# A change to a kernel

A Trainium2 kernel in Tile for eight cores. Each change is traced through the code before it is run; then its result is given, and at the end why.

## The inputs

From the reference program:

~~~python
D_MODEL = 1024
BATCH = 1
SEQ = 512
DEPTH = 1
S5_GROUPS = 16
S5_GROUP_DIM = 16
S5_WIDTH = S5_GROUPS * S5_GROUP_DIM
S5_STATE = 64
S5_DT_MIN = 1e-3
S5_DT_MAX = 1e-1
MLSTM_HEADS = 4
MLSTM_HEAD_DIM = 96
MLSTM_WIDTH = MLSTM_HEADS * MLSTM_HEAD_DIM
MLSTM_CHUNK = 128
CONV_WIDTH = 4
FOX_HEADS = 6
FOX_HEAD_DIM = 64
FOX_WIDTH = FOX_HEADS * FOX_HEAD_DIM
FOX_BLOCK = 128
N_BRANCHES = 3
FFN_HIDDEN = -(-8 * D_MODEL // (3 * 256)) * 256
EPS = 1e-6
IN_SIZES = (S5_WIDTH,
            MLSTM_WIDTH,
            MLSTM_WIDTH,
            MLSTM_WIDTH,
            MLSTM_HEADS,
            MLSTM_HEADS,
            FOX_WIDTH,
            FOX_WIDTH,
            FOX_WIDTH,
            FOX_HEADS,
            N_BRANCHES * D_MODEL)
N_IN = S5_WIDTH + 3 * MLSTM_WIDTH + 2 * MLSTM_HEADS + 3 * FOX_WIDTH + FOX_HEADS + N_BRANCHES * D_MODEL
kernel_name = 'hybrid_s5_mlstm_fox_adaln'
~~~

The reference program's inputs, by name, type and shape, before any split over the cores:

~~~text
x: bfloat16 [1, 512, 1024]
c: bfloat16 [1, 1024]
mod_w: bfloat16 [1, 1024, 6144]
mod_b: bfloat16 [1, 6144]
norm1_g: bfloat16 [1, 1024]
norm2_g: bfloat16 [1, 1024]
w_in: bfloat16 [1, 1024, 5646]
b_in: bfloat16 [1, 5646]
s5_a_re: bfloat16 [1, 16, 64]
s5_a_im: bfloat16 [1, 16, 64]
s5_log_dt: bfloat16 [1, 16]
s5_b_re: bfloat16 [1, 16, 64, 16]
s5_b_im: bfloat16 [1, 16, 64, 16]
s5_c_re: bfloat16 [1, 16, 16, 64]
s5_c_im: bfloat16 [1, 16, 16, 64]
s5_d: bfloat16 [1, 256]
s5_w_glu: bfloat16 [1, 256, 256]
mlstm_conv_w: bfloat16 [1, 4, 384]
mlstm_conv_b: bfloat16 [1, 384]
mlstm_wq: bfloat16 [1, 4, 96, 96]
mlstm_wk: bfloat16 [1, 4, 96, 96]
mlstm_norm_g: bfloat16 [1, 384]
w_up_s5: bfloat16 [1, 256, 1024]
w_up_mlstm: bfloat16 [1, 384, 1024]
w_up_fox: bfloat16 [1, 384, 1024]
w_out: bfloat16 [1, 1024, 1024]
ffn_w1: bfloat16 [1, 1024, 2816]
ffn_w3: bfloat16 [1, 1024, 2816]
ffn_w2: bfloat16 [1, 2816, 1024]
final_g: bfloat16 [1024]
~~~

## The kernel

This version passes the check below. Parts that the changes do not touch are left out, as marked.

~~~python
import math
import concourse.bass as bass
from concourse import mybir
from concourse.masks import make_identity
BF = mybir.dt.bfloat16
F32 = mybir.dt.float32
ALU = mybir.AluOpType
ACT = mybir.ActivationFunctionType
AX = mybir.AxisListType
G8 = [list(range(8))]
C8 = ("core_a", "core_b", "hbm")
EPS = 1e-6
NWARM = 7
O_QK, O_V, O_O, O_I, O_F = 256, 640, 1024, 1408, 1412
O_FQ, O_FF, O_G = 1416, 2568, 2574
NEG = -1.0e30
def input_shard_spec():
    return {
        "c": (None, C8),
        "mod_w": (None, C8, None),
        "w_up_s5": (None, None, C8),
        "w_up_mlstm": (None, None, C8),
# ... lines 23 to 36 left out
def kernel(tc, ins, outs):
    nc = tc.nc
    V, A, P, T, S = nc.vector, nc.scalar, nc.gpsimd, nc.tensor, nc.sync
# ... lines 40 to 46 left out
    def sb(shape, dt=F32, name=None, tag=None, bufs=1):
        cnt[0] += 1
        return pool.tile(shape, dt, name=f"{name}_{cnt[0]}", tag=tag or (f"a_{name}" if in_arm[0] else f"{name}_{cnt[0]}"), bufs=bufs)
    def ps(name="ps", tag="ps"):
        cnt[0] += 1
        return pp.tile([128, 512], F32, tag=tag, name=f"{name}_{cnt[0]}", bufs=5 if tag == "ps" else 3)
    def psb(name="psb"):
        cnt[0] += 1
        return pp.tile([128, 1024], BF, tag="ps", name=f"{name}_{cnt[0]}", bufs=5)
    def mm(o, l, r, start, stop):
        T.matmul(o, lhsT=l, rhs=r, start=start, stop=stop)
# ... lines 58 to 91 left out
    WHY = "the arm is only entered for these ranks"
    S.dma_start(out=cT[:], in_=ins["c"][0, :, None])
    S.dma_start(out=mw[:, 0:2048], in_=ins["mod_w"][0, :, 0:2048])
    for g in range(2):
        S.dma_start(out=cvL[64 * g:64 * g + 64, 2:3], in_=ins["s5_log_dt"][0:1, g:g + 1].broadcast_to([64, 1]))
    S.dma_start(out=cvL[:, 1:2], in_=ins["s5_a_im"][0].rearrange("g n -> (g n)")[:, None])
    S.dma_start(out=cvL[:, 0:1], in_=ins["s5_a_re"][0].rearrange("g n -> (g n)")[:, None])
# ... lines 99 to 102 left out
    def loads_rows():
        S.dma_start(out=rowsB[6:7, 0:32], in_=b_in[:, bass.ds(pid * 32, 32)])
        S.dma_start(out=rowsB[7:8, 0:32], in_=ins["s5_d"][:, :])
        S.dma_start(out=rowsB[0:3, :], in_=b_in[0, O_G:O_G + 3072].rearrange("(g n) -> g n", g=3)[:, bass.ds(pid * 128, 128)])
    def loads_mlstm(pm):
# ... lines 108 to 116 left out
        for i in range(1, 3):
            S.dma_start(out=wh[:, :, 96 * i:96 * i + 96], in_=w_in[:, :, bass.ds(pm * 96 + O_QK + 384 * i, 96)])
        S.dma_start(out=ngb[:], in_=ins["mlstm_norm_g"][0:1, bass.ds(pm * 96, 96)].broadcast_to([128, 96]))
        loads_rest()
    def loads_fox(pf, h2):
        for i in range(3):
            S.dma_start(out=wh[:, :, 128 * i:128 * i + 64], in_=w_in[:, :, bass.ds(pf * 64 + (O_FQ + 384 * i - 256), 64)])
            S.dma_start(out=wh[:, :, 128 * i + 64:128 * i + 128], in_=w_in[:, :, bass.ds(h2 * 64 + (O_FQ + 384 * i), 64)])
            if i == 0:
                S.dma_start(out=wif[:, :, 0:6], in_=w_in[:, :, O_FF:O_FF + 6])
                S.dma_start(out=brow[:, 0:1158], in_=b_in[:, O_FQ:O_G])
        loads_rows()
        loads_rest()
    def loads_rest():
# ... lines 131 to 152 left out
        for c in range(4):
            S.dma_start(out=fgb[32 * c:32 * c + 32, :], in_=ins["final_g"][None, 256 * c:256 * c + 256].broadcast_to([32, 256]))
    onesf = sb([128, 128], F32, "onesf")
    V.memset(onesf[:], 1.0)
    pre = sb([128, 1], F32, "pre")
    A.activation(pre[:], onesf[:, 0:1], ACT.Tanh)
    ident = sb([128, 128], BF, "ident")
    make_identity(nc, ident[:])
    onesb = sb([128, 128], BF, "onesb")
    V.memset(onesb[:], 1.0)
    mstrip = sb([128, 640], BF, "mstrip")
    V.memset(mstrip[:, 0:512], 0.0)
# ... lines 165 to 175 left out
    NA = 138
    Lc = sb([128, NA], F32, "Lc")
    P.iota(Lc[:, 0:5], pattern=[[1, 5]], base=0, channel_multiplier=0, allow_small_or_imprecise_dtypes=True)
    P.iota(Lc[:, 5:9], pattern=[[-1, 4]], base=3, channel_multiplier=0, allow_small_or_imprecise_dtypes=True)
    P.memset(Lc[:, 9:10], 0.5)
    P.iota(Lc[:, 10:138], pattern=[[1, 128]], base=0, channel_multiplier=0, allow_small_or_imprecise_dtypes=True)
    identf = sb([128, 128], F32, "identf")
    V.tensor_copy(identf[:], ident[:])
    R4 = sb([32, 4, 32], F32, "R4")
    V.tensor_copy(R4[:], identf[0:32, None, 0:32].broadcast_to([32, 4, 32]))
    bb = sb([128, 2, 32], F32, "bb")
    P.memset(bb[:], 0.0)
# ... lines 188 to 198 left out
    with nc.allow_low_precision("a 0/1 matrix"):
        V.tensor_reduce(out=E16[:], in_=ident[:].rearrange("p (r q) -> p q r", q=16), axis=AX.X, op=ALU.add)
    V.tensor_reduce(out=E32[:], in_=identf[:].rearrange("p (c q) -> p q c", q=32), axis=AX.X, op=ALU.add)
    E = sb([128, 2, 32], BF, "E")
# ... lines 203 to 205 left out
    G = sb([128, 4, 32], F32, "G")
    V.tensor_copy(G[:], E32[:, None, :].broadcast_to([128, 4, 32]))
    cc_ = sb([128, 1], F32, "cc")
    A.activation(cc_[:], cT[:], ACT.Tanh, scale=0.5)
    cfs = sb([128, 1], F32, "cfs")
    V.scalar_tensor_tensor(out=cfs[:], in0=cc_[:], scalar=1.0, in1=cT[:], op0=ALU.add, op1=ALU.mult)
    cf = sb([128, 2], BF, "cf")
    V.tensor_scalar(out=cf[:, 0:1], in0=cfs[:], scalar1=0.5, scalar2=None, op0=ALU.mult)
    V.scalar_tensor_tensor(out=cf[:, 1:2], in0=cfs[:], scalar=0.5, in1=cf[:, 0:1], op0=ALU.mult, op1=ALU.subtract)
    modc = sb([128, 48], F32, "modc")
    msa = sb([128, 16], F32, "msa")
    msb = sb([128, 32], F32, "msb")
    mra = sb([128, 8, 16], F32, "mra")
    mrb = sb([128, 8, 32], F32, "mrb")
    def mod_local(lo, hi, ms):
        n = hi - lo
        mp = ps("modps")
        for j in range(n):
            mm(mp[:, 2 * j:2 * j + 2], mw[:, 128 * (lo + j):128 * (lo + j) + 128], cf[:], True, True)
        V.tensor_reduce(out=ms[:], in_=mp[:, 0:2 * n].rearrange("p (n two) -> p n two", two=2), axis=AX.X, op=ALU.add)
    def mod_sum(lo, hi, mr):
        V.tensor_reduce(out=modc[:, lo:hi], in_=mr[:].rearrange("p r f -> p f r"), axis=AX.X, op=ALU.add)
        V.tensor_tensor(out=modc[:, lo:hi], in0=modc[:, lo:hi], in1=cvA[:, lo:hi], op=ALU.add)
    MAGIC = 1.5 * 2 ** 23
    dt_ = sb([128, 1], F32, "dt")
# ... lines 231 to 242 left out
    def turns(a, k, e):
        e.tensor_scalar(out=k, in0=a, scalar1=MAGIC, scalar2=None, op0=ALU.add)
        e.tensor_scalar(out=k, in0=k, scalar1=-MAGIC, scalar2=None, op0=ALU.add)
        e.tensor_tensor(out=a, in0=a, in1=k, op=ALU.subtract)
    V.tensor_tensor(out=xa[:], in0=cvS[:, 0:1], in1=dt_[:], op=ALU.mult)
    A.activation(mg[:], Lc[:, 0:10], ACT.Exp, scale=xa[:])
    A.activation(thx[:], xa[:], ACT.Tanh, scale=0.5)
    V.tensor_scalar(out=th_[:, 0:1], in0=cvS[:, 1:2], scalar1=dt_[:], scalar2=1 / (2 * math.pi), op0=ALU.mult, op1=ALU.mult)
    V.tensor_tensor(out=rden[:], in0=cvS[:, 0:1], in1=cvS[:, 0:1], op=ALU.mult)
    turns(th_[:, 0:1], kq1[:], V)
    mod_local(0, 16, msa)
    V.tensor_scalar(out=th_[:, 1:2], in0=th_[:, 0:1], scalar1=4.0, scalar2=None, op0=ALU.mult)
    turns(th_[:, 1:2], kq1[:], V)
    V.tensor_scalar(out=kq1[:], in0=cvS[:, 1:2], scalar1=cvS[:, 1:2], scalar2=rden[:], op0=ALU.mult, op1=ALU.add)
# ... lines 257 to 274 left out
    def norm1_consts():
        tp = psb("rowsAT")
        T.transpose(tp[:, 0:56], rowsA[0:56, :], ident[0:56, 0:56])
        V.tensor_copy(cvA[:], tp[:, 0:56])
        mod_sum(0, 16, mra)
        V.scalar_tensor_tensor(out=s1[:], in0=modc[:, 8:16], scalar=1.0, in1=cvA[:, 48:56], op0=ALU.add, op1=ALU.mult)
        V.tensor_copy(sh1[:, 0, :], modc[:, 0:8])
        V.tensor_tensor(out=sh1[:, 1, :], in0=modc[:, 0:8], in1=sh1[:, 0, :], op=ALU.subtract)
    for tb in range(4):
        A.activation(sqj[:], xt[:, tb, :], ACT.Square, accum_out=ssq[:, tb:tb + 1])
        tp = psb("xTp")
        for k in range(8):
            T.transpose(tp[:, 128 * k:128 * k + 128], xt[:, tb, 128 * k:128 * k + 128], ident[:])
        V.tensor_copy(xT[:, :, 128 * tb:128 * tb + 128], tp[:].rearrange("p (k t) -> p k t", k=8))
        if tb == 1:
# ... lines 290 to 292 left out
    for i in range(NWARM):
        mm(wu[:], ident[:], mw[:, 512 * (i % 4):512 * (i % 4) + 512], True, True)
    P.tensor_scalar(out=var[:], in0=ssq[:], scalar1=1.0 / 1024, scalar2=EPS, op0=ALU.mult, op1=ALU.add)
    P.tensor_tensor(out=rst[:], in0=var[:], in1=mhalf[:], op=ALU.pow)
    def bcast_cols(col, rows_=128, n=4):
        dg = sb([128, 4, 128], F32, "dg", "s_dg", 2)
        V.tensor_tensor(out=dg[:, 0:n, :], in0=identf[:, None, :].broadcast_to([128, n, 128]),
                        in1=col[:, :, None].broadcast_to([128, n, 128]), op=ALU.mult)
        bp = ps("bp")
        mm(bp[0:rows_, 0:128 * n], onesf[:, 0:rows_], dg[:, 0:n, :].rearrange("p t s -> p (t s)"), True, True)
        return bp
    rb1 = sb([128, 512], F32, "rb1")
    whs = sb([128, 8, 96], BF, "whs")
# ... lines 306 to 308 left out
    def make_rb1():
        bp = bcast_cols(rst[:])
        A.copy(rb1[:], bp[:])
    def xs_act():
        for k in (6, 7):
            A.activation(xs[:, k, :], xT[:, k, :], ACT.Copy, scale=s1[:, k:k + 1])
    def xs_dve(lo=0, hi=6):
        for k in range(lo, hi):
            V.tensor_scalar(out=xs[:, k, :], in0=xT[:, k, :], scalar1=s1[:, k:k + 1], scalar2=None, op0=ALU.mult)
    def rows_b():
        tp = psb("rowsBT")
        T.transpose(tp[:, 0:32], rowsB[:], ident[0:32, 0:32])
        V.tensor_copy(cv[:], tp[:, 0:32])
    def row_bias(o, n, nm):
        rp = ps("rp")
        for k in range(8):
            mm(rp[:, 0:n], sh1[:, 0, k:k + 1].broadcast_to([128, 128]), wh[:, k, o:o + n], k == 0, False)
        mm(rp[:, 0:n], onesb[0:1, :], browc[:, o:o + n], False, True)
        rw = sb([128, n], F32, nm)
        def out():
            V.tensor_copy(rw[:], rp[:, 0:n])
            return rw
        return out
    pw = sb([128, 2, 9], F32, "pw")
    Q = sb([128, 2, 5, 32], F32, "Q")
    X = sb([128, 2, 4, 32], BF, "X")
# ... lines 335 to 338 left out
    def bl(ap, n):
        return ap[:, :, None].broadcast_to([128, n, 32])
    def bf_(ap, n):
        return ap[:, None, :].broadcast_to([128, n, 32])
    def cmul(n, pr, pi, br, bi, outr, outi, nm, neg_i=False):
        ta = sb([128, n, 32], F32, "ta" + nm)
        tb_ = sb([128, n, 32], F32, "tb" + nm)
        P.tensor_tensor(out=ta[:], in0=bl(pr, n), in1=bf_(br, n), op=ALU.mult)
        P.tensor_tensor(out=tb_[:], in0=bl(pi, n), in1=bf_(bi, n), op=ALU.mult)
        P.tensor_tensor(out=outr, in0=ta[:], in1=tb_[:], op=ALU.subtract)
        P.tensor_tensor(out=ta[:], in0=bl(pr, n), in1=bf_(bi, n), op=ALU.mult)
        P.tensor_tensor(out=tb_[:], in0=bl(pi, n), in1=bf_(br, n), op=ALU.mult)
        P.tensor_tensor(out=ta[:] if neg_i else outi, in0=ta[:], in1=tb_[:], op=ALU.add)
        if neg_i:
            P.tensor_scalar(out=outi, in0=ta[:], scalar1=-1.0, scalar2=None, op0=ALU.mult)
    def s5_coef():
        P.tensor_tensor(out=pw[:], in0=sc[:, :, 0:9], in1=mg[:, None, 0:9].broadcast_to([128, 2, 9]), op=ALU.mult)
        sm = sb([128, 8], F32, "sm")
        are, aim, q_ = cvS[:, 0:1], cvS[:, 1:2], pw[:, 0, 1:2]
# ... lines 358 to 364 left out
        P.tensor_scalar(out=sm[:, 4:5], in0=q_, scalar1=are, scalar2=sm[:, 4:5], op0=ALU.mult, op1=ALU.subtract)
        P.tensor_tensor(out=sm[:, 3:5], in0=sm[:, 3:5], in1=rden[:].broadcast_to([128, 2]), op=ALU.mult)
        cr, ci = sm[:, 3:4], sm[:, 4:5]
        t1 = sb([128, 2, 16], F32, "t16a")
# ... lines 369 to 375 left out
    def s5_x():
        cmul(4, pw[:, 1, 5:9], pw[:, 0, 5:9], bb[:, 0, :], bb[:, 1, :], X[:, 0], X[:, 1], "x")
    def s5_ct():
        tp = psb("cTp")
        for i in range(2):
            T.transpose(tp[0:64, 32 * i:32 * i + 32], Cin[:, i, :], ident[0:32, 0:32])
        for g in range(2):
            V.tensor_copy(Ct[64 * g:64 * g + 64, :, 16 * g:16 * g + 16],
                          tp[0:64, 0:64].rearrange("p (i g q) -> p i g q", i=2, g=2)[:, :, g, :])
    dd = sb([32, 32], F32, "dd")
    def s5_q():
        cmul(5, pw[:, 1, 0:5], pw[:, 0, 0:5], Ct[:, 0, :], Ct[:, 1, :], Q[:, 0], Q[:, 1], "q", neg_i=True)
        for i in range(2):
            P.tensor_copy(Y1[:, i], Q[:, i, 1:5, :].rearrange("p l (g q) -> p g l q", g=2))
        P.tensor_scalar(out=dd[:], in0=identf[0:32, 0:32], scalar1=cv[0:32, 7:8], scalar2=None, op0=ALU.mult)
    def rbs_copy():
        for s in range(4):
            P.tensor_copy(rbs[32 * s:32 * s + 32, :], rb1[32 * s:32 * s + 32, :].rearrange("p (b s) -> p s b", s=4)[:, s, :])
    u4 = sb([128, 1], F32, "u4")
    def s5_mats():
        tp = psb("w1T")
        for i in range(2):
            T.transpose(tp[:, 128 * i:128 * i + 128], X[:, i].rearrange("p a b -> p (a b)"), ident[:])
        V.tensor_copy(W1[:].rearrange("p a b -> p (a b)"), tp[:, 0:256])
        kp = ps("kp")
        mm(kp[0:32, 0:128], bb[:, 0, :], Q[:, 0, 0:4, :].rearrange("p l q -> p (l q)"), True, False)
        mm(kp[0:32, 0:128], bb[:, 1, :], Q[:, 1, 0:4, :].rearrange("p l q -> p (l q)"), False, False)
        mm(kp[0:32, 0:32], identf[0:32, 0:32], dd[:], False, True)
        for s in range(4):
            V.tensor_copy(Tm[32 * s:32 * s + 32, :, s:4, :],
                          kp[0:32, 0:32 * (4 - s)].rearrange("p (l g q) -> p g l q", g=2, q=16))
    def s5_u_mm():
        up = ps("up")
        for s in range(4):
            for k in range(8):
                mm(up[32 * s:32 * s + 32, 0:128], ws5[:, k, :],
                   xs[:, k, :].rearrange("p (b s) -> p s b", s=4)[:, s, :], k == 0, k == 7)
        return up
    def s5_u_out(up):
# ... lines 415 to 418 left out
        V.tensor_tensor(out=ub[:], in0=ubp[0:32, 0:1], in1=cv[0:32, 6:7], op=ALU.add)
        mm(ubp[:, 1:2], R4[:].rearrange("p s c -> p (s c)"), ub[:], True, True)
        V.tensor_copy(u4[:], ubp[:, 1:2])
        U = sb([128, 128], BF, "U")
        uf = sb([128, 128], F32, "uf")
        V.tensor_tensor(out=uf[:], in0=up[:, 0:128], in1=rbs[:], op=ALU.mult)
        V.tensor_scalar(out=U[:], in0=uf[:], scalar1=u4[:], scalar2=None, op0=ALU.add)
        return U
    def s5_scan_a(U):
        vp = ps("vp")
        for i in range(2):
            mm(vp[:, 128 * i:128 * i + 128], W1[:, i, :], U[:], True, True)
        Cb = sc[:, 1:2, 10:138].broadcast_to([128, 2, 128])
        Sn = sc[:, 0, 10:138]
        v2 = vp[:, 0:256].rearrange("p (i b) -> p i b", i=2)
        r1 = sb([128, 2, 128], F32, "r1")
        r2 = sb([128, 2, 128], F32, "r2")
        V.tensor_tensor(out=r1[:], in0=v2, in1=Cb, op=ALU.mult)
        V.tensor_tensor(out=r2[:, 0, :], in0=vp[:, 128:256], in1=Sn, op=ALU.mult)
        V.scalar_tensor_tensor(out=r2[:, 1, :], in0=vp[:, 0:128], scalar=-1.0, in1=Sn, op0=ALU.mult, op1=ALU.mult)
        V.tensor_tensor(out=r1[:], in0=r1[:], in1=r2[:], op=ALU.add)
        return r1, r2
    def s5_scan_b(r1, r2):
        Cb = sc[:, 1:2, 10:138].broadcast_to([128, 2, 128])
        Sn = sc[:, 0, 10:138]
        st = sb([128, 2, 128], F32, "st")
        rho = mg[:, 4:5].broadcast_to([128, 128])
        for i in range(2):
            V.tensor_tensor_scan(out=st[:, i, :], data0=rho, data1=r1[:, i, :], initial=0.0, op0=ALU.mult, op1=ALU.add)
        V.tensor_tensor(out=r1[:], in0=st[:], in1=Cb, op=ALU.mult)
        V.scalar_tensor_tensor(out=r2[:, 0, :], in0=st[:, 1, :], scalar=-1.0, in1=Sn, op0=ALU.mult, op1=ALU.mult)
        V.tensor_tensor(out=r2[:, 1, :], in0=st[:, 0, :], in1=Sn, op=ALU.mult)
        Sb = sb([128, 2, 129], BF, "Sb")
        V.memset(Sb[:, :, 0:1], 0.0)
        V.tensor_tensor(out=Sb[:, :, 1:129], in0=r1[:], in1=r2[:], op=ALU.add)
        return Sb
    def s5_out(U, Sb):
        yp = ps("yp")
        mm(yp[:, 0:128], Tm[:].rearrange("p g l q -> p (g l q)"), U[:], True, False)
        mm(yp[:, 0:128], Y1[:, 0].rearrange("p g l q -> p (g l q)"), Sb[:, 0, 0:128], False, False)
        mm(yp[:, 0:128], Y1[:, 1].rearrange("p g l q -> p (g l q)"), Sb[:, 1, 0:128], False, True)
        ysq = sb([128, 128], F32, "ysq")
        A.activation(ysq[:], yp[:, 0:128], ACT.Square)
        V.tensor_scalar(out=ysq[:], in0=ysq[:], scalar1=0.044715, scalar2=1.0, op0=ALU.mult, op1=ALU.add)
        V.tensor_tensor(out=ysq[:], in0=ysq[:], in1=yp[:, 0:128], op=ALU.mult)
        yth = sb([128, 128], F32, "yth")
        A.activation(yth[:], ysq[:], ACT.Tanh, scale=math.sqrt(2 / math.pi))
        V.scalar_tensor_tensor(out=gy2[:], in0=yth[:], scalar=1.0, in1=yp[:, 0:128], op0=ALU.add, op1=ALU.mult)
# ... lines 467 to 470 left out
    def gate_bias():
        tp = psb("rowsNT")
        T.transpose(tp[:, 0:8], rowsN[:], ident[0:8, 0:8])
        V.tensor_copy(cvN[:], tp[:, 0:8])
        gb = ps("gb")
        for i in range(3):
            for k in range(8):
                mm(gb[:, i:i + 1], wg[:, k, i, :], sh1[:, 0, k:k + 1], k == 0, k == 7)
        V.tensor_tensor(out=gbh[:], in0=gb[:, 0:3], in1=cv[:, 0:3], op=ALU.add)
        V.tensor_scalar(out=gbh[:], in0=gbh[:], scalar1=0.5, scalar2=None, op0=ALU.mult)
    def gate_mm(i, lo=0, hi=8):
        if lo == 0:
            gps.append(ps("gp", "hold"))
        for k in range(lo, hi):
            mm(gps[i][:], wg[:, k, i, :], xs[:, k, :], k == 0, k == 7)
    def gate_out(i):
        gt = sb([128, 512], F32, "gtm", "s_gtm", 3)
        V.tensor_tensor(out=gt[:], in0=gps[i][:], in1=rb1[:], op=ALU.mult)
        A.activation(tg[:, i, :], gt[:], ACT.Tanh, bias=gbh[:, i:i + 1], scale=0.5)
    wgl = sb([128, 2, 2, 128], BF, "wgl")
    xmT = sb([128, 512], BF, "xmT")
    def up_prep():
        for g in range(2):
            for m in range(2):
                P.tensor_copy(wgl[:, g, m, :].rearrange("p (r q) -> p r q", q=16), wglu[:, g, :].rearrange("p (r m q) -> p m r q", m=2, q=16)[:, m])
        P.tensor_scalar(out=wus[:], in0=wus[:], scalar1=0.25, scalar2=None, op0=ALU.mult)
    def own_x():
        xmp = psb("xmp")
        for tb in range(4):
            T.transpose(xmp[:, 128 * tb:128 * tb + 128], xm[:, tb, :], ident[:])
        A.copy(xmT[:], xmp[:, 0:512])
    def cumsum(sp, nh):
        spc = sb([128, nh, 4], F32, "spc")
        V.memset(spc[:], 0.0)
        V.tensor_copy(spc[:, :, 1:2], sp[:, :, 0:1])
        V.tensor_tensor(out=spc[:, :, 2:3], in0=spc[:, :, 1:2], in1=sp[:, :, 1:2], op=ALU.add)
        V.tensor_tensor(out=spc[:, :, 3:4], in0=spc[:, :, 2:3], in1=sp[:, :, 2:3], op=ALU.add)
        cp = ps("cp")
        n = 4 * nh
        mm(cp[:, 0:n], triu[:], sp[:].rearrange("p h t -> p (h t)"), True, False)
        mm(cp[:, 0:n], onesf[:], spc[:].rearrange("p h t -> p (h t)"), False, True)
        cs = sb([128, nh, 4], F32, "cs")
        V.tensor_copy(cs[:].rearrange("p h t -> p (h t)"), cp[:, 0:n])
        return cs
    def pre_gates(o):
        rwf = row_bias(o, 2, "rwf")()
        fp = ps("fp")
        for tb in range(4):
            for k in range(8):
                mm(fp[:, 2 * tb:2 * tb + 2], xs[:, k, 128 * tb:128 * tb + 128], wh[:, k, o:o + 2], k == 0, k == 7)
        ff = sb([128, 2, 4], F32, "ff")
        return rwf, fp, ff
    def pre_gates_out(rwf, fp, ff):
        for h in range(2):
            V.tensor_tensor(out=ff[:, h, :], in0=fp[:, 0:8].rearrange("p (t h) -> p h t", h=2)[:, h, :], in1=rst[:], op=ALU.mult)
            V.tensor_scalar(out=ff[:, h, :], in0=ff[:, h, :], scalar1=rwf[:, h:h + 1], scalar2=None, op0=ALU.add)
    def mlstm():
# ... lines 528 to 530 left out
        V.memset(va[:, :, 96:97], 1.0)
        V.tensor_tensor(out=whs[:], in0=wh[:, :, 0:96], in1=s1[:, :, None].broadcast_to([128, 8, 96]), op=ALU.mult)
        zq = ps("zq", "hold")
        for k in range(8):
            mm(zq[0:96, :], whs[:, k, :], xT[:, k, :], k == 0, False)
        def w_lo(lo, hi):
            for k in range(lo, hi):
                V.scalar_tensor_tensor(out=wlo[:, k, :], in0=wh[:, k, 0:96], scalar=s1[:, k:k + 1], in1=whs[:, k, :], op0=ALU.mult, op1=ALU.subtract)
# ... lines 539 to 551 left out
        for t in range(4):
            P.tensor_scalar(out=dconv[0:96, t, :], in0=ident[0:96, 0:96], scalar1=cv[0:96, 9 + t:10 + t], scalar2=None, op0=ALU.mult)
        qb = sb([96, 1], F32, "qb")
        V.tensor_tensor(out=qb[:], in0=zb[0:96, 0:1], in1=cv[0:96, 8:9], op=ALU.add)
        zf = sb([96, 512], F32, "zf", "s_fs2", 3)
        V.tensor_tensor(out=zf[:], in0=zq[0:96, :], in1=rb1[0:96, :], op=ALU.mult)
# ... lines 558 to 560 left out
        tq = psb("tq")
        T.transpose(tq[0:96, 0:96], wq[:], ident[0:96, 0:96])
        T.transpose(tq[0:96, 96:192], wk[:], ident[0:96, 0:96])
        wqk = sb([96, 192], BF, "wqk")
        A.copy(wqk[:], tq[0:96, 0:192])
        pg = pre_gates(288)
        Bp = ps("Bp")
        mm(Bp[0:96, 0:96], wqk[:, 96:192], wqk[:, 0:96], True, True)
        V.scalar_tensor_tensor(out=xp[0:96, 1, 3:515], in0=zf[:], scalar=qb[:], in1=xp[0:96, 0, 3:515], op0=ALU.add, op1=ALU.subtract)
        pre_gates_out(*pg)
# ... lines 571 to 587 left out
        V.tensor_tensor(out=g[:], in0=ff[:, 0, :], in1=cs, op=ALU.add)
# ... lines 589 to 592 left out
        vof = sb([128, 4, 96], F32, "vof", "s_vof", 1)
        def vo_half(hf):
            vo = ps("vo")
            for t in range(2):
                tb = 2 * hf + t
                for k in range(8):
                    mm(vo[:, 192 * t:192 * t + 192], xs[:, k, 128 * tb:128 * tb + 128], wh[:, k, 96:288], k == 0, k == 7)
            return vo
        def vo_out(hf, vo, o):
            dst = vof if o else va
            for t in range(2):
                tb = 2 * hf + t
                V.scalar_tensor_tensor(out=dst[:, tb, 0:96], in0=vo[:, 192 * t + 96 * o:192 * t + 96 * o + 96], scalar=rst[:, tb:tb + 1],
                                       in1=rw[:, 96 * o:96 * o + 96], op0=ALU.mult, op1=ALU.add)
# ... lines 607 to 609 left out
        V.scalar_tensor_tensor(out=cxf[:], in0=cth[:], scalar=1.0, in1=cvp[0:96, :], op0=ALU.add, op1=ALU.mult)
        cx = sb([96, 2, 512], BF, "cx")
        A.copy(cx[:, 0, :], cxf[:])
        V.tensor_tensor(out=cx[:, 1, :], in0=cxf[:], in1=cx[:, 0, :], op=ALU.subtract)
        Mb = sb([128, 512], F32, "Mb", "s_cb", 2)
        V.tensor_tensor_scan(out=Mb[:], data0=zcol[:].broadcast_to([128, 512]), data1=gb[:], initial=0.0, op0=ALU.max, op1=ALU.max)
        rp = ps("rp")
        for n, (i, j) in enumerate(((0, 0), (1, 0), (0, 1))):
# ... lines 618 to 620 left out
        D = Df[:, 0:2048].rearrange("p (j t) -> p j t", j=4)
# ... lines 622 to 625 left out
        rr = sb([96, 2, 512], BF, "rr")
        A.copy(rr[:, 0, :], rp[0:96, :])
        V.tensor_tensor(out=rr[:, 1, :], in0=rp[0:96, :], in1=rr[:, 0, :], op=ALU.subtract)
        A.activation(Dd, dm[:], ACT.Exp, scale=-1.0)
# ... lines 630 to 633 left out
        for tb in range(4):
            mm(mp[:, tb:tb + 1], Mb[0:1, 128 * tb:128 * tb + 128], onesf[0:1, 0:1], True, True)
        fl = sb([128, 4], F32, "fl")
        V.tensor_tensor(out=fl[:], in0=cs, in1=mp[:, 0:4], op=ALU.subtract)
# ... lines 638 to 648 left out
        def s_block(i):
            sp_ = ps("sps")
            for j in range(i + 1):
                for n, (a, b) in enumerate(((0, 0), (1, 0), (0, 1))):
                    mm(sp_[:, 128 * j:128 * j + 128], rr[:, a, 128 * j:128 * j + 128], cx[:, b, 128 * i:128 * i + 128], n == 0, n == 2)
            V.tensor_tensor(out=pt[:, i, 0:i + 1, :], in0=sp_[:, 0:128 * (i + 1)].rearrange("p (j t) -> p j t", t=128),
                            in1=D[:, 0:i + 1, 128 * i:128 * i + 128], op=ALU.mult)
        def n_block(i):
            for j in range(i + 1):
                mm(n3[:, i, :], pt[:, i, j, :], va[:, j, :], j == 0, j == i)
            A.activation(sj[:], n3[:, i, 0:96], ACT.Square, accum_out=sq[:, i:i + 1])
        def norm():
            V.scalar_tensor_tensor(out=fl[:], in0=n3[:, :, 96], scalar=-1.0, in1=fl[:], op0=ALU.mult, op1=ALU.max)
            V.tensor_tensor(out=r[:], in0=n3[:, :, 96], in1=fl[:], op=ALU.max)
            V.reciprocal(r[:], r[:])
            V.tensor_tensor(out=c_[:], in0=r[:], in1=r[:], op=ALU.mult)
            V.tensor_tensor(out=c_[:], in0=c_[:], in1=sq[:], op=ALU.mult)
            V.tensor_scalar(out=c_[:], in0=c_[:], scalar1=1.0 / 96, scalar2=EPS, op0=ALU.mult, op1=ALU.add)
            P.tensor_tensor(out=c_[:], in0=c_[:], in1=mhalf[:], op=ALU.pow)
        def norm_b():
            V.scalar_tensor_tensor(out=c_[:], in0=c_[:], scalar=0.5, in1=r[:], op0=ALU.mult, op1=ALU.mult)
        def y_half(h):
            yp = psb("ypm")
            for i in (2 * h, 2 * h + 1):
                V.scalar_tensor_tensor(out=ys[:, i, :], in0=n3[:, i, 0:96], scalar=c_[:, i:i + 1], in1=go[:, i, :], op0=ALU.mult, op1=ALU.mult)
                T.transpose(yp[0:96, 128 * (i % 2):128 * (i % 2) + 128], ys[:, i, :], ident[:])
            A.copy(yt[0:96, 256 * h:256 * h + 256], yp[0:96, 0:256])
        rw = rwo()
        vo_out(0, vo0, 0)
# ... lines 678 to 696 left out
        U = s5_u_out(up)
# ... lines 698 to 713 left out
    def fox():
# ... lines 715 to 732 left out
        def qk_mm(i, zq):
            for k in range(8):
                mm(zq[:], wh[:, k, 128 * i:128 * i + 128], xs[:, k, :], k == 0, k == 7)
# ... lines 736 to 738 left out
        for i in range(2):
            for k in range(8):
                mm(zb[:, i:i + 1], wh[:, k, 128 * i:128 * i + 128], sh1[:, 0, k:k + 1], k == 0, False)
            mm(zb[:, i:i + 1], browc[:, 128 * i:128 * i + 128], onesb[0:1, 0:1], False, True)
        s5_coef()
        s5_x()
        qkb = sb([128, 2], F32, "qkb")
        V.tensor_scalar(out=qkb[:, 0:1], in0=zb[:, 0:1], scalar1=0.125, scalar2=None, op0=ALU.mult)
        V.tensor_copy(qkb[:, 1:2], zb[:, 1:2])
        qk = []
        def qk_out(i, zq):
            zf = sb([128, 512], F32, "fzf", "s_fs2", 3)
            V.tensor_tensor(out=zf[:], in0=zq[:], in1=rb1[:], op=ALU.mult)
            t = sb([128, 512], BF, "fqk", "s_fqk", 2)
            A.activation(t[:], zf[:], ACT.Identity, bias=qkb[:, i:i + 1], scale=0.125 if i == 0 else 1.0)
            qk.append(t)
        pg = pre_gates(384)
        pre_gates_out(*pg)
        sp = sb([128, 2, 4], F32, "sp")
        A.activation(sp[:], pg[2][:], ACT.Softplus, scale=-1.0)
        qk_out(0, zq0)
        qAB = sb([128, 2, 128], BF, "qAB")
        P.tensor_copy(qAB[64:128, 0, :], qk[0][64:128, bass.ds(par * 128, 128)])
        P.tensor_copy(qAB[64:128, 1, :], qk[0][64:128, bass.ds(384 - par * 128, 128)])
        zq1 = ps("zqk")
        qk_mm(1, zq1)
        cs = cumsum(sp, 2)
        rows_b()
        s5_ct()
        rbs_copy()
        s5_q()
        bps = [bcast_cols(cs[:, h, :]) for h in range(2)]
        qk_out(1, zq1)
        cbs = []
        for h in range(2):
            cb = sb([128, 512], F32, "cb", "s_cb", 2)
            A.copy(cb[:], bps[h][:])
            cbs.append(cb)
        ysb = sb([128, 4, 128], BF, "fys")
        V.memset(ysb[:], 0.0)
        units = [(0, 0), (1, 0), (1, 1), (2, 0), (3, 0), (3, 1)]
        st = {}
        def scores(i, h):
            n = 128 * (i + 1)
            sp = ps("fs")
            if h == 0:
                mm(sp[:, 0:n], qk[0][0:64, 128 * i:n], qk[1][0:64, 0:n], True, False)
                mm(sp[:, 128 * i:n], ident[:], maskn, False, True)
            else:
                mm(sp[:, 0:n], qAB[64:128, i // 2, :], qk[1][64:128, 0:n], True, False)
                mm(sp[:, 0:n], ident[:], mkA[:] if i == 1 else mkB[:], False, True)
            s2 = sb([128, 512], F32, "fs2", "s_fs2", 3)
            mx = sb([128, 1], F32, "fmx", "s_fmx", 6)
            V.tensor_tensor_reduce(out=s2[:, 0:n], in0=sp[:, 0:n], in1=cbs[h][:, 0:n], scale=1.0, scalar=-3.0e38,
                                   op0=ALU.add, op1=ALU.max, accum_out=mx[:])
            nm = sb([128, 1], F32, "fnm", "s_fnm", 6)
            V.tensor_scalar(out=nm[:], in0=mx[:], scalar1=-1.0, scalar2=None, op0=ALU.mult)
            pe = sb([128, 512], BF, "fpe", "s_fpe", 4)
            rs = sb([128, 1], F32, "frs", "s_frs", 6)
            A.activation(pe[:, 0:n], s2[:, 0:n], ACT.Exp, bias=nm[:], accum_out=rs[:])
            st[i, h] = (pe, rs)
        def weighted(i, h):
            n = 128 * (i + 1)
            pe, rs = st[i, h]
            tp = psb("fpt")
            for j in range(i + 1):
                T.transpose(tp[:, 128 * j:128 * j + 128], pe[:, 128 * j:128 * j + 128], ident[:])
            pT = sb([128, 512], BF, "fpT", "s_fpT", 2)
            A.copy(pT[:, 0:n], tp[:, 0:n])
            op = ps("fo")
            for j in range(i + 1):
                mm(op[:, 0:64], pT[:, 128 * j:128 * j + 128], va[:, j, 64 * h:64 * h + 64], j == 0, j == i)
            V.reciprocal(rs[:], rs[:])
            if h == 0:
                dst = ysb[:, i, 0:64]
            else:
                dst = ysb[:, bass.ds(par if i == 1 else 3 - par, 1), 64:128].rearrange("p o n -> p (o n)")
            V.tensor_scalar(out=dst, in0=op[:, 0:64], scalar1=rs[:], scalar2=None, op0=ALU.mult)
        def y_half(hf):
            yp = psb("ypf")
            for i in (2 * hf, 2 * hf + 1):
                T.transpose(yp[:, 128 * (i % 2):128 * (i % 2) + 128], ysb[:, i, :], ident[:])
            A.copy(yt[:, 256 * hf:256 * hf + 256], yp[:, 0:256])
        scores(*units[0])
        scores(*units[1])
        rwo = row_bias(256, 128, "rwv")
        va = sb([128, 4, 128], BF, "fva")
        vps = []
        for hf in range(2):
            vp = ps("fv")
            for t in range(2):
                tb = 2 * hf + t
                for k in range(8):
                    mm(vp[:, 128 * t:128 * t + 128], xs[:, k, 128 * tb:128 * tb + 128], wh[:, k, 256:384], k == 0, k == 7)
            vps.append(vp)
            if hf == 0:
                rw = rwo()
            for t in range(2):
                tb = 2 * hf + t
                V.scalar_tensor_tensor(out=va[:, tb, :], in0=vp[:, 128 * t:128 * t + 128], scalar=rst[:, tb:tb + 1], in1=rw[:], op0=ALU.mult, op1=ALU.add)
        scores(*units[2])
        gate_mm(0, 0, 4)
        weighted(*units[0])
        scores(*units[3])
        gate_mm(0, 4, 8)
        weighted(*units[1])
        scores(*units[4])
        gate_mm(1, 0, 4)
        weighted(*units[2])
        scores(*units[5])
        gate_mm(1, 4, 8)
        up_prep()
        y_half(0)
        up = s5_u_mm()
        weighted(*units[3])
        mod_local(16, 48, msb)
        gate_bias()
        weighted(*units[4])
        U = s5_u_out(up)
        weighted(*units[5])
        s5_mats()
        y_half(1)
        sa = s5_scan_a(U)
        gate_mm(2)
        Sb = s5_scan_b(*sa)
        gate_out(0)
        s5_out(U, Sb)
        own_x()
        gate_out(1)
        gate_out(2)
    in_arm[0] = True
    with tc.If(pid < 4) as cmp:
        mlstm()
        gps.clear()
    with cmp.Else():
        fox()
        gps.clear()
    in_arm[0] = False
    NS = 16
    ya = sb([128, 2, 8, 256], BF, "ya", "yabuf")
    ysr = sb([128, 8, 128], BF, "ysr")
    ma = sb([128, 2, 8, 256], BF, "ma", "xtbuf")
    xa1 = sb([128, 2, 8, 256], BF, "xa1", "hTbuf")
    ssr = sb([128, 2, 8, 2], F32, "ssr")
    rsv = sb([128, 4, 1024], BF, "rsv")
    of = sb([128, 2, 8, 256], BF, "of", "mwbuf")
    AG = "R p f -> S p R f"
    HB = [(0, 128), (128, 128), (256, 96)]
    with tc.collective(replica_groups=G8, shared_outs=[mrb[:], ysr[:], ya[:], ma[:], xa1[:], ssr[:], rsv[:], of[:]], sems=NS) as cc:
        sem = iter(cc.sems)
        def gather(dst, src, pat=AG, **kw):
            sm_ = next(sem)
            cc.remote_dma_broadcast_einops(dst, src, remote_sem=sm_, repeat=pat, **kw)
            return sm_
        def arrived(sm_, dst):
            cc.wait_inc(sm_, 16, acquire=[dst])
        m_b = gather(mrb[:], msb[:])
        m_y = [gather(ya[:, h], yt[:, 256 * h:256 * h + 256]) for h in range(2)]
        arrived(m_b, mrb[:])
        md = modc[:, 16:48]
        P.tensor_tensor(out=md, in0=mrb[:, 0], in1=cvA[:, 16:48], op=ALU.add)
        for r in range(1, 8):
            P.tensor_tensor(out=md, in0=md, in1=mrb[:, r], op=ALU.add)
        g1h = sb([128, 1], F32, "g1h")
        P.tensor_scalar(out=g1h[:], in0=modc[:, bass.ds(pid + 16, 1)], scalar1=0.5, scalar2=None, op0=ALU.mult)
        s2c = sb([128, 8], F32, "s2c")
        P.tensor_scalar(out=s2c[:], in0=modc[:, 32:40], scalar1=1.0, scalar2=None, op0=ALU.add)
        P.tensor_tensor(out=s2c[:], in0=s2c[:], in1=cvN[:], op=ALU.mult)
        sh2 = sb([128, 8], BF, "sh2")
        P.tensor_copy(sh2[:], modc[:, 24:32])
        m_s = gather(ysr[:], gy2[:], "R (a p) b -> S (R p) a b", sizes={"p": 16})
        arrived(m_y[0], ya[:, 0])
        arrived(m_y[1], ya[:, 1])
        arrived(m_s, ysr[:])
        yo = sb([128, 2, 512], BF, "yo")
        mgd = sb([128, 512], BF, "mgd")
        m_m = []
        mts = []
        def up_heads(h):
            a12 = ps("a12")
            for r in range(4):
                mm(a12[:, 0:256], wum[:, r, :], ya[0:96, h, r, :], r == 0, r == 3)
            for r in range(4):
                mm(a12[:, 256:512], wuf[:, r, :], ya[:, h, 4 + r, :], r == 0, r == 3)
            return a12
        def up_heads_out(h, a12):
            hs = slice(256 * h, 256 * h + 256)
            mt = sb([128, 512], F32, "mt", "s_gtm", 3)
            for i in range(2):
                V.scalar_tensor_tensor(out=mt[:, 256 * i:256 * i + 256], in0=tg[:, 1 + i, hs], scalar=1.0, in1=a12[:, 256 * i:256 * i + 256], op0=ALU.add, op1=ALU.mult)
            V.tensor_tensor(out=mt[:, 0:256], in0=mt[:, 0:256], in1=mt[:, 256:512], op=ALU.add)
            mts.append(mt)
        fb = sb([128, 6], F32, "fb")
        V.memset(fb[:], 0.0)
        def ffn_bias():
            bp = ps("ffb")
            for wi, w in enumerate((w1, w3)):
                for b, (o, n) in enumerate(HB):
                    for k in range(8):
                        mm(bp[0:n, 3 * wi + b:3 * wi + b + 1], w[:, k, o:o + n], sh2[:, k:k + 1], k == 0, k == 7)
            V.tensor_copy(fb[:, 0:2], bp[:, 0:2])
            V.tensor_copy(fb[:, 3:5], bp[:, 3:5])
            V.tensor_copy(fb[0:96, 2:3], bp[0:96, 2:3])
            V.tensor_copy(fb[0:96, 5:6], bp[0:96, 5:6])
        def scale_w(w, e, lo, hi):
            for k in range(lo, hi):
                if e is A:
                    A.activation(w[:, k, :], w[:, k, :], ACT.Copy, scale=s2c[:, k:k + 1])
                else:
                    V.tensor_scalar(out=w[:, k, :], in0=w[:, k, :], scalar1=s2c[:, k:k + 1], scalar2=None, op0=ALU.mult)
        g2b = sb([128, 1024], BF, "g2b")
        def make_g2b():
            for hf in range(2):
                dg = sb([128, 4, 128], BF, "dgb", "dgb", 2)
                V.tensor_tensor(out=dg[:], in0=ident[:, None, :].broadcast_to([128, 4, 128]),
                                in1=modc[:, 40 + 4 * hf:44 + 4 * hf, None].broadcast_to([128, 4, 128]), op=ALU.mult)
                bp = ps("g2p")
                mm(bp[:], onesb[:], dg[:].rearrange("p t s -> p (t s)"), True, True)
                A.copy(g2b[:, 512 * hf:512 * hf + 512], bp[:])
        def scale_w2(i):
            n = 128 if i < 2 else 96
            V.tensor_tensor(out=w2[0:n, i, :], in0=w2[0:n, i, :], in1=g2b[0:n, :], op=ALU.mult)
        a12 = up_heads(0)
        up_heads_out(0, a12)
        for m in range(2):
            gp = ps("glu")
            for g in range(2):
                mm(gp[:], wgl[:, g, m, :], ysr[:, 4 * g:4 * g + 4, :].rearrange("p a b -> p (a b)"), g == 0, g == 1)
            gt = sb([128, 512], BF, "gt", "gt", 2)
            A.activation(gt[:], gp[:], ACT.Tanh, scale=0.25)
            V.scalar_tensor_tensor(out=yo[:, m, :].rearrange("p (b t) -> p t b", t=4), in0=gt[:].rearrange("p (t b) -> p t b", t=4),
                                   scalar=1.0, in1=ysr[:, 4 * m:4 * m + 4, :], op0=ALU.add, op1=ALU.mult)
        pre2 = sb([128, 1], F32, "pre2")
        A.activation(pre2[:], zcol[:], ACT.Silu)
        a12 = up_heads(1)
        for h in range(2):
            hs = slice(256 * h, 256 * h + 256)
            a0 = ps("a0")
            for g in range(2):
                mm(a0[:, 0:256], wus[:, g, :], yo[:, g, hs], g == 0, g == 1)
            if h == 1:
                up_heads_out(1, a12)
            mt = sb([128, 512], F32, "mt", "s_gtm", 3)
            V.scalar_tensor_tensor(out=mt[:, 0:256], in0=tg[:, 0, hs], scalar=1.0, in1=a0[:, 0:256], op0=ALU.add, op1=ALU.mult)
            V.tensor_tensor(out=mgd[:, hs], in0=mts[h][:, 0:256], in1=mt[:, 0:256], op=ALU.add)
            m_m.append(gather(ma[:, h], mgd[:, hs]))
        ffn_bias()
        x1 = sb([128, 512], BF, "x1")
        ss1 = sb([128, 4], F32, "ss1")
        m_x, m_q = [], []
        def w_out(h):
            hs = slice(256 * h, 256 * h + 256)
            arrived(m_m[h], ma[:, h])
            xp1 = ps("x1p")
            for r in range(8):
                mm(xp1[:, 0:256], wo[:, r, :], ma[:, h, r, :], r == 0, r == 7)
            for t in range(2):
                V.scalar_tensor_tensor(out=x1[:, 256 * h + 128 * t:256 * h + 128 * t + 128].rearrange("p (r q) -> p r q", q=16),
                                       in0=xp1[:, 0:256].rearrange("p (r t q) -> p r t q", t=2, q=16)[:, :, t, :], scalar=g1h[:],
                                       in1=xmT[:, hs].rearrange("p (r t q) -> p r t q", t=2, q=16)[:, :, t, :], op0=ALU.mult, op1=ALU.add)
            m_x.append(gather(xa1[:, h], x1[:, hs]))
        def x1_sq(h):
            hs = slice(256 * h, 256 * h + 256)
            sq1 = sb([128, 256], BF, "sq1", "sq1", 2)
            A.activation(sq1[:], x1[:, hs], ACT.Square)
            sp1 = ps("sq1p")
            for t in range(2):
                mm(sp1[:, t:t + 1], sq1[:, 128 * t:128 * t + 128], onesb[:, 0:1], True, True)
            V.tensor_copy(ss1[:, 2 * h:2 * h + 2], sp1[:, 0:2])
            m_q.append(gather(ssr[:, h], ss1[:, 2 * h:2 * h + 2]))
        scale_w(w1, V, 0, 4)
        scale_w(w3, A, 0, 4)
        w_out(0)
        scale_w(w1, V, 4, 8)
        w_out(1)
        x1_sq(0)
        scale_w(w3, A, 4, 6)
        scale_w(w3, V, 6, 8)
        x1_sq(1)
        hid = sb([128, 3, 512], BF, "hid", "s_D")
        part = sb([128, 4, 1024], BF, "part", "yabuf")
        m_r = []
        xs_ = []
        r2s, rbs2, x1ms = [], [], []
        def ffn_pre(h):
            arrived(m_x[h], xa1[:, h])
            arrived(m_q[h], ssr[:, h])
            r2 = sb([128, 2], F32, "r2c", "r2c", 2)
            V.tensor_reduce(out=r2[:], in_=ssr[:, h].rearrange("p r f -> p f r"), axis=AX.X, op=ALU.add)
            V.tensor_scalar(out=r2[:], in0=r2[:], scalar1=1.0 / 1024, scalar2=EPS, op0=ALU.mult, op1=ALU.add)
            P.tensor_tensor(out=r2[:], in0=r2[:], in1=mhalf[:, 0:2], op=ALU.pow)
            rb = sb([128, 256], F32, "rb", "rb", 2)
            x1m = sb([128, 8, 32], BF, "x1m", "x1m", 2)
            P.tensor_copy(x1m[:].rearrange("p k (t q) -> p k t q", t=2),
                          xa1[:, h].rearrange("p k (t r q) -> p k t r q", t=2, q=16)[:, :, :, bass.ds(pid, 1), :].rearrange("p k t o q -> p k t (o q)"))
            r2s.append(r2)
            rbs2.append(rb)
            x1ms.append(x1m)
        def ffn_rb(h):
            bp = bcast_cols(r2s[h][:], 128, 2)
            A.copy(rbs2[h][:], bp[:, 0:256])
        def ffn_up(h):
            hs = slice(256 * h, 256 * h + 256)
            rb, x1m = rbs2[h], x1ms[h]
            for b, (o, n) in enumerate(HB):
                p1 = ps("f1")
                p3 = ps("f3", "hold")
                for k in range(8):
                    mm(p1[0:n, 0:256], w1[:, k, o:o + n], xa1[:, h, k, :], k == 0, k == 7)
                for k in range(8):
                    mm(p3[0:n, 0:256], w3[:, k, o:o + n], xa1[:, h, k, :], k == 0, k == 7)
                if h == 0 and b == 0:
                    ffn_rb(0)
                    ffn_pre(1)
                if h == 0 and b == 1:
                    ffn_rb(1)
                    scale_w2(2)
                a1_ = sb([128, 512], F32, "fa1", "s_gtm", 3)
                V.tensor_tensor(out=a1_[0:n, 0:256], in0=p1[0:n, 0:256], in1=rb[0:n, :], op=ALU.mult)
                sl = sb([128, 256], BF, "fsl", "fsl", 2)
                A.activation(sl[0:n, :], a1_[0:n, 0:256], ACT.Silu, bias=fb[0:n, b:b + 1])
                V.tensor_tensor(out=a1_[0:n, 256:512], in0=p3[0:n, 0:256], in1=rb[0:n, :], op=ALU.mult)
                V.scalar_tensor_tensor(out=hid[0:n, b, hs], in0=a1_[0:n, 256:512], scalar=fb[0:n, 3 + b:4 + b], in1=sl[0:n, :], op0=ALU.add, op1=ALU.mult)
            xs = ps("xs", "hold")
            for c in range(4):
                for kk in range(2):
                    mm(xs[32 * c:32 * c + 32, 128 * kk:128 * kk + 128], x1m[:, 2 * c + kk, :], ident[:], kk == 0, False)
            xs_.append(xs)
        def ffn_down(h):
            for t in range(2):
                tb = 2 * h + t
                for hf in range(2):
                    dp = ps("dn")
                    for b, (o, n) in enumerate(HB):
                        mm(dp[:], hid[0:n, b, 128 * tb:128 * tb + 128], w2[0:n, b, 512 * hf:512 * hf + 512], b == 0, b == 2)
                    if hf == 0:
                        A.copy(part[:, tb, 0:512], dp[:])
                    else:
                        V.tensor_copy(part[:, tb, 512:1024], dp[:])
                sm_ = next(sem)
                cc.remote_dma_broadcast_einops(rsv[:, tb, :], part[:, tb, :], remote_sem=sm_,
                                               rearrange="R (S q) f -> S (R q) f", sizes={"q": 16})
                m_r.append(sm_)
        def final_norm(h):
            xs = xs_[h]
            for t in range(2):
                tb = 2 * h + t
                arrived(m_r[tb], rsv[:, tb, :])
                for c in range(4):
                    mm(xs[32 * c:32 * c + 32, 0:256], E[:, t, :], rsv[:, tb, 256 * c:256 * c + 256], False, t == 1)
            fj = sb([128, 256], BF, "fj")
            fs = sb([128, 2], F32, "fs", "fs", 2)
            A.activation(fj[:], xs[:, 0:256], ACT.Square, accum_out=fs[:, 0:1])
            gp = ps("gs")
            mm(gp[:, 0:1], G[:].rearrange("p c q -> p (c q)"), fs[:, 0:1], True, True)
            V.tensor_scalar(out=fs[:, 1:2], in0=gp[:, 0:1], scalar1=1.0 / 1024, scalar2=EPS, op0=ALU.mult, op1=ALU.add)
            P.tensor_tensor(out=fs[:, 1:2], in0=fs[:, 1:2], in1=mhalf[:, 0:1], op=ALU.pow)
            yf = sb([128, 256], BF, "yf", "yf", 2)
            V.scalar_tensor_tensor(out=yf[:], in0=xs[:, 0:256], scalar=fs[:, 1:2], in1=fgb[:], op0=ALU.mult, op1=ALU.mult)
            sm_ = gather(of[:, h], yf[:])
            arrived(sm_, of[:, h])
            for c in range(4):
                S.dma_start(out=out[0, 256 * h:256 * h + 256, 256 * c:256 * c + 256].rearrange("(r q) n -> q r n", r=8),
                            in_=of[32 * c:32 * c + 32, h])
        ffn_pre(0)
        make_g2b()
        scale_w2(0)
        scale_w2(1)
        ffn_up(0)
        ffn_down(0)
        ffn_up(1)
        final_norm(0)
        ffn_down(1)
        final_norm(1)
    es.close()
~~~

## The check

Each version is built for the chip and then run in the instruction-level simulator with its race detector on. The run must end, and the outputs must be finite and agree with the reference within bounds. A version can fail by a data race, a semaphore race, a deadlock, NaN or inf, wrong values, a read of memory that it has not written, or a refusal by the build. The simulator fills memory that was never written with NaN and refuses most reads of bytes that still belong to an earlier tile. Tile gives a tile its slot at its first write; tiles of one tag take their slots in the order in which the code first writes them, while other ready work may be reordered; a deadlock over slots is found when the kernel is built.

## Change 1, to the kernel above

~~~diff
--- before.py
+++ after.py
@@ -947,14 +947,16 @@
                 else:
                     V.tensor_scalar(out=w[:, k, :], in0=w[:, k, :], scalar1=s2c[:, k:k + 1], scalar2=None, op0=ALU.mult)
         g2b = sb([128, 1024], BF, "g2b")
-        def make_g2b():
-            for hf in range(2):
-                dg = sb([128, 4, 128], BF, "dgb", "dgb", 2)
-                V.tensor_tensor(out=dg[:], in0=ident[:, None, :].broadcast_to([128, 4, 128]),
-                                in1=modc[:, 40 + 4 * hf:44 + 4 * hf, None].broadcast_to([128, 4, 128]), op=ALU.mult)
-                bp = ps("g2p")
-                mm(bp[:], onesb[:], dg[:].rearrange("p t s -> p (t s)"), True, True)
-                A.copy(g2b[:, 512 * hf:512 * hf + 512], bp[:])
+        dgs = []
+        def g2_diag(hf):
+            dg = sb([128, 4, 128], BF, "dgb", "dgb", 2)
+            V.tensor_tensor(out=dg[:], in0=ident[:, None, :].broadcast_to([128, 4, 128]),
+                            in1=modc[:, 40 + 4 * hf:44 + 4 * hf, None].broadcast_to([128, 4, 128]), op=ALU.mult)
+            dgs.append(dg)
+        def make_g2b(hf):
+            bp = ps("g2p")
+            mm(bp[:], onesb[:], dgs[hf][:].rearrange("p t s -> p (t s)"), True, True)
+            A.copy(g2b[:, 512 * hf:512 * hf + 512], bp[:])
         def scale_w2(i):
             n = 128 if i < 2 else 96
             V.tensor_tensor(out=w2[0:n, i, :], in0=w2[0:n, i, :], in1=g2b[0:n, :], op=ALU.mult)
@@ -1008,6 +1010,8 @@
             m_q.append(gather(ssr[:, h], ss1[:, 2 * h:2 * h + 2]))
         scale_w(w1, V, 0, 4)
         scale_w(w3, A, 0, 4)
+        g2_diag(0)
+        g2_diag(1)
         w_out(0)
         scale_w(w1, V, 4, 8)
         w_out(1)
@@ -1049,16 +1053,19 @@
                     mm(p3[0:n, 0:256], w3[:, k, o:o + n], xa1[:, h, k, :], k == 0, k == 7)
                 if h == 0 and b == 0:
                     ffn_rb(0)
+                    make_g2b(0)
                     ffn_pre(1)
                 if h == 0 and b == 1:
+                    make_g2b(1)
                     ffn_rb(1)
-                    scale_w2(2)
                 a1_ = sb([128, 512], F32, "fa1", "s_gtm", 3)
                 V.tensor_tensor(out=a1_[0:n, 0:256], in0=p1[0:n, 0:256], in1=rb[0:n, :], op=ALU.mult)
                 sl = sb([128, 256], BF, "fsl", "fsl", 2)
                 A.activation(sl[0:n, :], a1_[0:n, 0:256], ACT.Silu, bias=fb[0:n, b:b + 1])
                 V.tensor_tensor(out=a1_[0:n, 256:512], in0=p3[0:n, 0:256], in1=rb[0:n, :], op=ALU.mult)
                 V.scalar_tensor_tensor(out=hid[0:n, b, hs], in0=a1_[0:n, 256:512], scalar=fb[0:n, 3 + b:4 + b], in1=sl[0:n, :], op0=ALU.add, op1=ALU.mult)
+                if h == 0:
+                    scale_w2(b)
             xs = ps("xs", "hold")
             for c in range(4):
                 for kk in range(2):
@@ -1101,9 +1108,6 @@
                 S.dma_start(out=out[0, 256 * h:256 * h + 256, 256 * c:256 * c + 256].rearrange("(r q) n -> q r n", r=8),
                             in_=of[32 * c:32 * c + 32, h])
         ffn_pre(0)
-        make_g2b()
-        scale_w2(0)
-        scale_w2(1)
         ffn_up(0)
         ffn_down(0)
         ffn_up(1)
~~~

### Trace

1. The diff, hunk by hunk.
- Hunk 1: `make_g2b()` is split. `g2_diag(hf)` writes a `dg` tile (tag `dgb`, bufs 2, [128, 4, 128] BF) and appends it to `dgs`. `make_g2b(hf)` takes one `ps` slot, runs one matmul and copies 512 columns into `g2b`.
- Hunk 2: `g2_diag(0)` and `g2_diag(1)` are called after the first `scale_w` pair, before `w_out(0)`.
- Hunk 3: inside `ffn_up`, `make_g2b(0)` goes at h=0, b=0, and `make_g2b(1)` at h=0, b=1. `scale_w2(2)` leaves b=1, and `scale_w2(b)` is added at the end of each b for h=0.
- Hunk 4: `make_g2b()`, `scale_w2(0)` and `scale_w2(1)` are removed before `ffn_up(0)`.

2. The diagonals' inputs. `modc[:, 40 + 4 * hf:44 + 4 * hf, None]` reads columns 40..43 for hf=0 and 44..47 for hf=1. `md = modc[:, 16:48]` is written by the P chain (one add with `cvA`, then r=1..7) after `arrived(m_b, mrb[:])`. Those lines stand well before `w_out(0)` in the code, so Tile records V's read after P's last write. `ident` is written at the start. Both operands of the `tensor_tensor` are in SBUF and start at partition 0, which is legal for VectorE. This closes.

3. The `dgb` slots. Could the second `dg` overwrite the first before its matmul? The tag has bufs 2 and exactly two tiles are ever written: hf=0 and hf=1. Each has its own slot, 128*4*2 = 1024 bytes per partition, the same as before. `dgs` holds them in order, so `dgs[0]` and `dgs[1]` exist before `ffn_up(0)` is traced. The longer life costs no slot to any other tile. This closes.

4. The PSUM slots. Does an extra `ps` tile inside `ffn_up` form a cycle? Tag `ps` has 5 slots, `hold` has 3. At h=0, b=0 the order of first writes in `ps` is `f1`, `bp` (from `ffn_rb(0)`), `g2p`. At b=1 it is `f1`, `g2p`, `bp`. At b=2 it is `f1`. The sixth, the `bp` of b=1, needs a slot that one of the first five has freed, such as that of the b=0 `f1`, whose reader is `V.tensor_tensor(... in0=p1[0:n, 0:256], in1=rb[0:n, :])`. That needs `rbs2[0]`, copied by A from the first `bp`, which depends on nothing later. `g2p` is freed by `A.copy`, which needs its own matmul and, for the `g2p` of b=1, the earlier `scale_w2(0)`. No wait points forward. In `hold`, three `f3` tiles are followed by `xs`, unchanged. The matmul output is 512 fp32, one 2 KiB bank, which the Trainium skill gives as the limit of one matmul in "PSUM — Partial Sum Buffer". This closes.

5. The order at h=0, b=0. The calls run: `p1` and `p3` matmuls, `ffn_rb(0)`, `make_g2b(0)`, `ffn_pre(1)`, the `a1_`/`sl`/`hid` lines, then `scale_w2(0)`. `make_g2b(0)` executes `A.copy(g2b[:, 512 * hf:512 * hf + 512], bp[:])` with hf=0, so it writes `g2b[:, 0:512]`.

6. What does `scale_w2(0)` read? The body is unchanged: `n = 128`, and `V.tensor_tensor(out=w2[0:n, i, :], in0=w2[0:n, i, :], in1=g2b[0:n, :], op=ALU.mult)`. The operand `g2b[0:128, :]` spans all 1024 columns. Question: who has written `g2b[:, 512:1024]` by this point? The only writer of `g2b` is the `A.copy` in `make_g2b`. With hf=1 it is called only under `if h == 0 and b == 1`, one trip later. The call before `ffn_up(0)`, which used to fill both halves, is removed in hunk 4. `g2b` carries its own tag with bufs=1, so no other tile under that tag supplies the bytes.

7. Could the scheduler save it by running `make_g2b(1)` earlier? Tile takes dependencies from the order in which the code is traced. At the read, the later copy into columns 512..1023 is a write after a read of the same bytes, so it is ordered behind `scale_w2(0)`. Reordering of ready work cannot put it in front. The read of unwritten bytes is therefore certain on every schedule, with 512 columns on 128 partitions affected.

8. The later trips. At b=1, `make_g2b(1)` runs before `scale_w2(1)`, so `g2b` is whole and `w2[:, 1, :]` gets the right factor. At b=2, `scale_w2(2)` reads `g2b[0:96, :]`, also whole. Only i=0 is wrong. Left to run on, `w2[:, 0, 512:1024]` would become NaN from the fill, and `ffn_down(0)` would carry it into `part[:, tb, 512:1024]` and `rsv`.

9. The removed block. `ffn_down(0)` reads `w2` only after `ffn_up(0)` has issued all three `scale_w2` calls, and the scaling runs once per i because of `if h == 0`. No semaphore or `arrived` leaves or enters, `ffn_pre(1)` keeps its place, and the `next(sem)` sequence is the same, since no `gather` or `ffn_down` call is moved. This closes.

10. Weighing. Diagonals, slots, banks and semaphores hold up. One certain fault stands: at h=0, b=0 the first `scale_w2` reads the upper half of `g2b` before its only writer is called. The NaN in the products is a consequence of that read, so the first failure expected is the read of memory never written; a report of NaN is the nearest alternative.

Verdict before the run: it reads memory that it has not written, or goes out of bounds (chance of passing: 2 in 100).

### Result

The version read memory that it had not written, or went out of bounds.

~~~text
concourse.bass_interp.WorkerFailure: Worker process crashed during simulation: 1 (exit code 1), 2 (exit code 1), 3 (exit code 1), 5 (exit code 1), 6 (exit code 1), 7 (exit code 1)
Worker 1 raised RuntimeError: Attempt to read data for sbuf tensor g2b_327_1664 (id: 241) accessed memory that's partially uninitialized
(The other workers' errors are in this exception's `raised`, and on stderr.)
~~~

## Trying a fix

Step 6 found this fault. Worker 1's `g2b_327_1664` (id 241) is `g2b`, "partially uninitialized" because columns 512 to 1023 await `make_g2b(1)`. The added `scale_w2(b)` runs one trip early at b = 0. The repair holds `scale_w2(0)` until b = 1, which keeps the two-trip build.

~~~diff
--- before.py
+++ after.py
@@ -1065,5 +1065,7 @@
                 V.tensor_tensor(out=a1_[0:n, 256:512], in0=p3[0:n, 0:256], in1=rb[0:n, :], op=ALU.mult)
                 V.scalar_tensor_tensor(out=hid[0:n, b, hs], in0=a1_[0:n, 256:512], scalar=fb[0:n, 3 + b:4 + b], in1=sl[0:n, :], op0=ALU.add, op1=ALU.mult)
-                if h == 0:
+                if h == 0 and b == 1:
+                    scale_w2(0)
+                if h == 0 and b > 0:
                     scale_w2(b)
             xs = ps("xs", "hold")
~~~

Both `A.copy` writes of `g2b` now precede every `scale_w2` in the traced order. Each third of `w2` is still scaled once, before `ffn_down(0)` reads it. No tile, semaphore or send is added, and `ps` keeps the order that step 4 checked. The remaining risk is a fault later in the run that the crash hid, such as one in the moved diagonals; steps 2 and 3 make that unlikely. Chance of passing: 94 in 100.

The patched version passed the check.

The pass confirms that no read of unwritten bytes is left and that the crash hid no second fault the check can see; the patched version was not run on a chip. The patch cures the fault. It gives up the one-scaling-per-trip spread: indices 0 and 1 are both scaled at the end of b = 1. Moving `make_g2b(1)` into b = 0 would also put both halves before `scale_w2(0)`, but no run tested that.

## Why change 1 failed

The rule comes from the message and the code: every SBUF byte that a VectorE instruction of this kernel reads needs a writer earlier in traced order. Before the change, `make_g2b()` filled both halves ahead of `scale_w2(0)`. A chip would be harmed too (not run): by the code, `w2[:, 0, 512:1024]` would be multiplied by whatever SBUF held and go into the output.

The trace in hindsight. Steps 6 and 7 decided the case and hold: the read spans 1024 columns when 512 have been written, and the later copy cannot be ordered in front of it. "Partially" in the message agrees with the half-written tile. The pass of the patched version supports, for the simulator, what steps 3, 4 and 9 closed: the patch keeps the two `dgb` tiles, the `g2p` slots inside `ffn_up` and the semaphore sequence. The trace named no second fault, and none showed.

To carry over. When a whole-tile producer is split into parts and interleaved with its consumers across loop trips, check for the first consumer which columns it reads and whether every part that writes them has been called by then.
